# A change to a kernel

A Trainium2 kernel in Tile for eight cores. Each change is traced through the code before it is run; then its result is given, and at the end why.

## The inputs

From the reference program:

~~~python
D_MODEL = 1024
BATCH = 1
SEQ = 1024
DEPTH = 1
PLE_DIM = 256
WIDTH_A = 1024
CONV_A = 3
WIDTH_B = 1024
CONV_B = 31
N_GROUPS = 4
EXPERTS_PER_GROUP = 8
N_EXPERTS = N_GROUPS * EXPERTS_PER_GROUP
TOP_K_IN_GROUP = 2
D_EXPERT = 512
ROW_BLOCK = 128
EPS = 1e-6
IN_COLS = 3 * WIDTH_A + 2 * WIDTH_B + 2 * D_MODEL
kernel_name = "hybrid_conv_conformer_hiermoe_ple"
_drawn_inputs = setup_float32
def setup_float32(seed: int = 0) -> dict:
    key = jax.random.key(0)
    ks = jax.random.split(key, 32)
    n = lambda k, shape, s: jax.random.normal(k, shape, jnp.float32) * s
    L, D = DEPTH, D_MODEL
    return {
        "x": n(ks[0], (BATCH, SEQ, D), 1.0),
        "p": n(ks[1], (DEPTH, BATCH, SEQ, PLE_DIM), 1.0),
        "mix_norm_g": 1.0 + n(ks[2], (L, D), 0.02),
        "w_in": n(ks[3], (L, D, IN_COLS), D ** -0.5),
        "conv_a_w": n(ks[4], (L, CONV_A, WIDTH_A), CONV_A ** -0.5),
        "w_out_a": n(ks[5], (L, WIDTH_A, D), WIDTH_A ** -0.5),
        "conv_b_w": n(ks[6], (L, CONV_B, WIDTH_B), CONV_B ** -0.5),
        "conv_b_b": n(ks[7], (L, WIDTH_B), 0.02),
        "ln_b_g": 1.0 + n(ks[8], (L, WIDTH_B), 0.02),
        "ln_b_b": n(ks[9], (L, WIDTH_B), 0.02),
        "w_out_b": n(ks[10], (L, WIDTH_B, D), WIDTH_B ** -0.5),
        "b_gate": n(ks[11], (L, 2 * D), 0.02),
        "w_o": n(ks[12], (L, D, D), D ** -0.5),
        "ffn_norm_g": 1.0 + n(ks[13], (L, D), 0.02),
        "w_router_group": n(ks[14], (L, D, N_GROUPS), D ** -0.5),
        "b_router_group": n(ks[15], (L, N_GROUPS), 0.01),
        "w_router_expert": n(ks[16], (L, D, N_EXPERTS), D ** -0.5),
        "b_router_expert": n(ks[17], (L, N_EXPERTS), 0.01),
        "w_exp_gate": n(ks[18], (L, N_EXPERTS, D, D_EXPERT), D ** -0.5),
        "w_exp_up": n(ks[19], (L, N_EXPERTS, D, D_EXPERT), D ** -0.5),
        "w_exp_down": n(ks[20], (L, N_EXPERTS, D_EXPERT, D), D_EXPERT ** -0.5),
        "ple_norm_g": 1.0 + n(ks[21], (L, D), 0.02),
        "w_ple_gate": n(ks[22], (L, D, D), D ** -0.5),
        "w_ple_proj": n(ks[23], (L, PLE_DIM, D), PLE_DIM ** -0.5),
        "final_norm_g": 1.0 + n(ks[24], (D,), 0.02),
    }
def setup_float32(seed=0):
    import zlib
    import numpy as np
    out = dict(_drawn_inputs(seed))
    spreads = {}
    factors = {'conv_b_b': 3.19,
     'ln_b_g': 4.443,
     'ln_b_b': 10.896,
     'b_gate': 4.237,
     'b_router_group': 64.0,
     'b_router_expert': 20.176,
     'ple_norm_g': 64.0,
     'final_norm_g': 8.122,
     'ffn_norm_g': 3.361}
    for name, (base, spread) in spreads.items():
        noise = np.random.default_rng([zlib.crc32(name.encode()), seed]).standard_normal(out[name].shape)
        drawn = base * np.exp(spread * noise) if base else spread * noise
        out[name] = __import__('jax').numpy.asarray(drawn.astype(out[name].dtype))
    for name, factor in factors.items():
        out[name] = (out[name] * factor).astype(out[name].dtype)
    return out
def setup_inputs():
    return {k: jnp.asarray(v).astype(jnp.bfloat16) for k, v in setup_float32(0).items()}
~~~

## The kernel

This version passes the check below. Parts that the changes do not touch are left out, as marked.

~~~python
import concourse.bass as bass
import concourse.tile as tile
from concourse import mybir
from concourse.kernels.custom_comms.operand import get_peer_info
from concourse.libnrt import PhysicalAddress, logical_to_physical_core_id
F32 = mybir.dt.float32
I32 = mybir.dt.int32
F16 = mybir.dt.float16
BF = mybir.dt.bfloat16
ALU = mybir.AluOpType
ACTF = mybir.ActivationFunctionType
AX = mybir.AxisListType
GROUPS = [list(range(8))]
MESH8 = ("core_a", "core_b", "hbm")
def input_shard_spec():
    return {
        "p": (None, None, MESH8, None),
        "conv_a_w": (None, None, MESH8),
        "conv_b_w": (None, None, MESH8),
        "conv_b_b": (None, MESH8),
    }
def kernel(tc, ins, outs):
    nc = tc.nc
    out = outs[0]
    V, S, G, PE = nc.vector, nc.scalar, nc.gpsimd, nc.tensor
# ... lines 26 to 28 left out
    with es:
# ... lines 30 to 32 left out
        work = es.enter_context(tc.sbuf_pool(name="work", bufs=2))
        es2 = ExitStack()
        early = es2.enter_context(tc.sbuf_pool(name="early", bufs=1))
        ps = es.enter_context(tc.psum_pool(name="ps", bufs=3))
        psa = es.enter_context(tc.psum_pool(name="psa", bufs=1))
        dram = es.enter_context(tc.tile_pool(name="dram", bufs=1, space=bass.MemoryType.DRAM))
        x_d = ins["x"]
        idf = const.tile([128, 128], F32, name="idf")
        G.memset(idf[:], 0.0)
        G.affine_select(out=idf[:], in_=idf[:], compare_op=ALU.not_equal, fill=1.0, base=0,
                        pattern=[[-1, 128]], channel_multiplier=1)
        idb = const.tile([128, 128], BF, name="idb")
        V.tensor_copy(out=idb[:], in_=idf[:])
        onesf = const.tile([128, 128], F32, name="onesf")
        V.memset(onesf[:], 1.0)
        onesh = const.tile([128, 128], F16, name="onesh")
        V.memset(onesh[:], 1.0)
        onesb = const.tile([128, 128], BF, name="onesb")
        V.memset(onesb[:], 1.0)
        lnb = const.tile([128, 128], BF, name="lnb")
        G.memset(lnb[:], -1.0)
        G.affine_select(out=lnb[:], in_=lnb[:], compare_op=ALU.is_gt, fill=0.0, base=0,
                        pattern=[[-1, 128]], channel_multiplier=1)
        iot = const.tile([128, 512], F16, name="iot")
        G.iota(iot[:], pattern=[[1, 512]], base=1, channel_multiplier=0, allow_small_or_imprecise_dtypes=True)
        G.memset(iot[:, 511:512], -5000.0)
        tok1 = const.tile([128, 8], F32, name="tok1")
        G.iota(tok1[:], pattern=[[128, 8]], base=1, channel_multiplier=1, allow_small_or_imprecise_dtypes=True)
        Hd = dram.tile([1024, 1024], BF, name="Hd")
        Yd = dram.tile([1024, 1024], BF, name="Yd")
        epst = const.tile([128, 1], F32, name="epst")
        V.memset(epst[:], 1e-6)
        warm = const.tile([128, 1], F32, name="warm")
        S.activation(out=warm[:], in_=onesf[:, 0:1], func=ACTF.Square)
        neghalf = const.tile([128, 1], F32, name="neghalf")
        V.memset(neghalf[:], -0.5)
        prg = early.tile([8, 128], BF, name="prg")
        prf = early.tile([8, 128], BF, name="prf")
        nc.gpsimd.dma_start(out=prf[:], in_=ins["ffn_norm_g"][0, :].rearrange("(k p) -> k p", p=128))
        nc.scalar.dma_start(out=prg[:], in_=ins["mix_norm_g"][0, :].rearrange("(k p) -> k p", p=128))
        xall = big.tile([128, 8, 1024], BF, name="xall", tag="S2")
        xt = [xall[:, b, :] for b in range(8)]
        win = big.tile([128, 7, 8, 128], BF, name="win", tag="S3")
        w_in = ins["w_in"]
        def load_x(hf, j):
            js = slice(j * 256, (j + 1) * 256)
            nc.sync.dma_start(out=xall[:, hf * 4:hf * 4 + 4, js],
                              in_=x_d[0, hf * 512:(hf + 1) * 512, js].rearrange("(b p) c -> p b c", p=128))
        def load_w(part, k0=0, k1=8):
            nc.sync.dma_start(
                out=win[:, part, k0:k1, :],
                in_=w_in[0, k0 * 128:k1 * 128, bass.ds(pid * 128 + part * 1024, 128)].rearrange("(k p) c -> p k c", p=128))
# ... lines 85 to 93 left out
        crow = early.tile([8, 4, 128], BF, name="crow", tag="sph", bufs=2)
# ... lines 95 to 97 left out
        prm = early.tile([32, 128], BF, name="prm")
# ... lines 99 to 107 left out
        wr = const.tile([128, 8, 36], BF, name="wr")
        nc.gpsimd.dma_start(out=wr[:, :, 0:4], in_=ins["w_router_group"][0, :, :].rearrange("(k p) c -> p k c", p=128))
        nc.gpsimd.dma_start(out=wr[:, :, 4:36], in_=ins["w_router_expert"][0, :, :].rearrange("(k p) c -> p k c", p=128))
        brb = const.tile([128, 36], BF, name="brb")
        nc.gpsimd.dma_start(out=brb[:, 0:4], in_=ins["b_router_group"][0:1, :].broadcast_to((128, 4)))
        nc.gpsimd.dma_start(out=brb[:, 4:36], in_=ins["b_router_expert"][0:1, :].broadcast_to((128, 32)))
        DEP = mybir.DependencyInfo(mybir.DependencyClass.Sync, mybir.DependencyReason.DATA)
        bulk = []
        def bload(out, in_):
            i = nc.sync.dma_start(out=out, in_=in_)
            if len(bulk) >= 3:
                tc.add_manual_dep(i.ins, bulk[-3].ins.name, DEP, reason="at most three bulk loads in flight")
            bulk.append(i)
        def keep_warm(n):
            pw_ = psa.tile([128, 512], F32, name="pw_", tag="ln2")
            for _ in range(n):
                PE.matmul(pw_[:], onesh[:], onesh[:].unsqueeze(1).broadcast_to((128, 4, 128)), start=True, stop=True)
        keep_warm(8)
        pq_ = ps.tile([128, 8], BF, name="pq_", tag="tp")
        PE.transpose(pq_[:], prg[:], idb[0:8, 0:8])
        gmix = const.tile([128, 8], F32, name="gmix")
        V.tensor_copy(out=gmix[:], in_=pq_[:])
        pows = []
        def rstd_of(ss, name, n=1):
            ms = work.tile([128, n], F32, name=name + "m", tag=f"ms{n}")
            V.tensor_scalar(out=ms[:], in0=ss, scalar1=1.0 / 1024, scalar2=1e-6, op0=ALU.mult, op1=ALU.add)
            r = work.tile([128, n], F32, name=name + "r", tag=f"rs{n}")
            pows.append(G.tensor_tensor(out=r[:], in0=ms[:], in1=neghalf[:].broadcast_to((128, n)), op=ALU.pow))
            return r
        ms = tc.manual_schedule(engines={mybir.EngineType.PE})
        ms.__enter__()
        hhi = big.tile([128, 8, 1024], F16, name="hhi", tag="S0")
        hlo = big.tile([128, 8, 1024], F16, name="hlo", tag="S1")
        Rb = early.tile([128, 1024], F32, name="Rb")
        def load_t(hf, k):
            hs = slice(hf * 512, (hf + 1) * 512)
            tp = ps.tile([128, 512], BF, name="tp", tag="tp")
            for b in range(4):
                PE.transpose(tp[:, b * 128:(b + 1) * 128], xall[:, hf * 4 + b, k * 128:(k + 1) * 128], idb[:])
            a_ = S.activation(out=hhi[:, k, hs], in_=tp[:], func=ACTF.Copy, scale=gmix[:, k:k + 1])
            v_ = V.scalar_tensor_tensor(out=hlo[:, k, hs], in0=tp[:], scalar=gmix[:, k:k + 1],
                                        in1=hhi[:, k, hs], op0=ALU.mult, op1=ALU.subtract)
            return a_, v_
        def load_r(hf, last):
            ss = work.tile([128, 4], F32, name="ssx")
            with tc.issue_after(last[0].ins), tc.issue_after(last[1].ins):
                load_sq(hf, ss, (0, 2), S)
                load_sq(hf, ss, (1, 3), V)
            return rstd_of(ss[:], "x", 4)
        def load_sq(hf, ss, bs, eng):
            for b in bs:
                sq = work.tile([128, 1024], BF, name="sq", tag="w2k", bufs=5)
                if eng is S:
                    S.activation(out=sq[:], in_=xt[hf * 4 + b], func=ACTF.Square, accum_out=ss[:, b:b + 1])
                else:
                    eng.scalar_tensor_tensor(out=sq[:], in0=xt[hf * 4 + b], scalar=1.0, in1=xt[hf * 4 + b],
                                             op0=ALU.mult, op1=ALU.mult, accum_out=ss[:, b:b + 1])
        def bcast_r(hf, r):
            pb = ps.tile([128, 512], F32, name="pb", tag="tp")
            for b in range(4):
                dg = work.tile([128, 128], F32, name="dg", bufs=2)
                V.tensor_scalar(out=dg[:], in0=idf[:], scalar1=r[:, b:b + 1], scalar2=None, op0=ALU.mult)
                PE.matmul(pb[:, b * 128:(b + 1) * 128], onesf[:], dg[:], start=True, stop=True)
            S.activation(out=Rb[:, hf * 512:(hf + 1) * 512], in_=pb[:], func=ACTF.Copy)
        UW = 1056
        u2 = early.tile([128, 2, UW + 4], F16, name="u2", tag="u2")
        V.memset(u2[:, :, 0:30], 0.0)
        V.memset(u2[:, :, 1054:UW + 4], 0.0)
        us_ = big.tile([128, 4, 2, UW], F16, name="us_", tag="S2")
        sendA = early.tile([128, 8, 128], F32, name="sendA", tag="sA")
        sendG = early.tile([128, 8, 2, 128], F32, name="sendG")
        sendB = early.tile([128, 8, 128], F32, name="sendB", tag="sB")
        s = early.tile([128, 1026], F32, name="s", tag="s")
        V.memset(s[:, 0:2], 0.0)
        def proj(part, h, before=None, into=None):
            p_ = into if into is not None else ps.tile([128, 512], F32, name=f"pj{part}", tag="mm", bufs=3)
            for k in range(8):
                if before:
                    before(k)
                PE.matmul(p_[:], win[:, part, k, :], hhi[:, k, h * 512:(h + 1) * 512], start=(k == 0), stop=False)
                PE.matmul(p_[:], win[:, part, k, :], hlo[:, k, h * 512:(h + 1) * 512], start=False, stop=(k == 7))
            return p_
        def scaled(p_, h, name):
            t = work.tile([128, 512], F32, name=name, tag="w2k", bufs=5)
            V.tensor_tensor(out=t[:], in0=p_[:], in1=Rb[:, h * 512:(h + 1) * 512], op=ALU.mult)
            return t
        def proj_u(h, pcg, pcv):
            us = slice(30 + h * 512, 30 + (h + 1) * 512)
            th = scaled(pcg, h, "th")
            S.activation(out=th[:], in_=th[:], func=ACTF.Tanh, scale=0.5)
            tv = scaled(pcv, h, "tv")
            V.scalar_tensor_tensor(out=tv[:], in0=th[:], scalar=1.0, in1=tv[:], op0=ALU.add, op1=ALU.mult)
            S.activation(out=u2[:, 0, us], in_=tv[:], func=ACTF.Copy)
            V.tensor_tensor(out=u2[:, 1, us], in0=tv[:], in1=u2[:, 0, us], op=ALU.subtract)
        def stack_u(h):
            lo, hi = (0, 539) if h == 0 else (539, UW)
            for c in range(4):
                for j in range(4):
                    (nc.gpsimd if j == 3 else nc.sync).dma_start(out=us_[32 * j:32 * j + 32, c, :, lo:hi],
                                                                 in_=u2[32 * c:32 * c + 32, :, lo + j:hi + j])
        def proj_s(h, before=None):
            acs = scaled(proj(1, h, before), h, "acs")
            V.tensor_tensor(out=acs[:], in0=acs[:], in1=Rb[:, h * 512:(h + 1) * 512], op=ALU.mult)
            pax = proj(2, h)
            V.tensor_tensor(out=s[:, 2 + h * 512:2 + (h + 1) * 512], in0=acs[:], in1=pax[:], op=ALU.mult)
        def conv_b(h):
            pc = ps.tile([128, 512], F32, name="pc", tag="mm", bufs=3)
            for m in range(8):
                for q in range(2):
                    for c in range(4):
                        o = h * 512 + 4 * m
                        PE.matmul(pc[32 * c:32 * c + 32, :], ws[:, c, m, :], us_[:, c, q, o:o + 512],
                                  start=(m == 0 and q == 0), stop=(m == 7 and q == 1))
            S.activation(out=sendB[:, 4 * h:4 * h + 4, :], in_=pc[:].rearrange("p (b t) -> p b t", t=128),
                         func=ACTF.Identity, bias=par[:, 3:4])
        def a2a(dst, src, pat, stream):
            with tc.collective(replica_groups=GROUPS, shared_outs=[dst], sems=1, stream=stream) as cc:
                (rs,) = cc.sems
                cc.remote_dma_broadcast_einops(dst, src, remote_sem=rs, rearrange=pat)
                cc.wait_inc(rs, 16, acquire=[dst])
        def allgather(dst, src, pat, stream):
            with tc.collective(replica_groups=GROUPS, shared_outs=[dst], sems=1, stream=stream) as cc:
                (rs,) = cc.sems
                cc.remote_dma_broadcast_einops(dst, src, remote_sem=rs, repeat=pat)
                cc.wait_inc(rs, 16, acquire=[dst])
        def proj_ab(h):
            c1 = work.tile([128, 512], F32, name="c1", tag="w2k", bufs=5)
            V.tensor_scalar(out=c1[:], in0=s[:, 2 + h * 512:2 + h * 512 + 512], scalar1=par[:, 2:3], scalar2=None, op0=ALU.mult)
            V.scalar_tensor_tensor(out=c1[:], in0=s[:, 1 + h * 512:1 + h * 512 + 512], scalar=par[:, 1:2], in1=c1[:],
                                   op0=ALU.mult, op1=ALU.add)
            V.scalar_tensor_tensor(out=c1[:], in0=s[:, h * 512:h * 512 + 512], scalar=par[:, 0:1], in1=c1[:],
                                   op0=ALU.mult, op1=ALU.add)
            tb = scaled(proj(0, h), h, "tb")
            V.tensor_tensor(out=sendA[:, 4 * h:4 * h + 4, :], in0=c1[:].rearrange("p (b t) -> p b t", t=128),
                            in1=tb[:].rearrange("p (b t) -> p b t", t=128), op=ALU.mult)
        def proj_g(h, js=(0, 1)):
            for j in js:
                tg = scaled(proj(5 + j, h), h, "tg")
                S.activation(out=sendG[:, 4 * h:4 * h + 4, j, :], in_=tg[:].rearrange("p (b t) -> p b t", t=128),
                             func=ACTF.Tanh, scale=0.5, bias=hbias[:, j:j + 1])
        recvA = early.tile([128, 8, 128], F32, name="recvA")
        recvG = early.tile([128, 8, 2, 128], F32, name="recvG")
        recvB = early.tile([128, 8, 128], F32, name="recvB")
# ... lines 251 to 256 left out
        v1 = proj(3, 1, into=psa.tile([128, 512], F32, name="pjv", tag="ln2"), before=lambda k: bcast_r(0, r0) if k == 4 else None)
# ... lines 258 to 260 left out
        proj_s(0, before=lambda k: bcast_r(1, r1) if k == 4 else None)
        proj_u(1, c1_, v1)
        stack_u(1)
        pp = ps.tile([128, 32], BF, name="pp", tag="tp")
        PE.transpose(pp[:], prm[:], idb[0:32, 0:32])
        par = const.tile([128, 32], F32, name="par")
        V.tensor_copy(out=par[:], in_=pp[:])
        hbias = const.tile([128, 2], F32, name="hbias")
        V.tensor_scalar(out=hbias[:], in0=par[:, 4:6], scalar1=0.5, scalar2=None, op0=ALU.mult)
        LNG, LNB = 6, 14
        cro = early.tile([8, 4, 4, 32], BF, name="cro", tag="sph", bufs=2)
        with tc.issue_after(l1[-1][1].ins):
            V.tensor_copy(out=cro[:], in_=crow[:].rearrange("m j (c i) -> m c j i", c=4))
        pf_ = ps.tile([128, 8], BF, name="pf_", tag="tp")
        PE.transpose(pf_[:], prf[:], idb[0:8, 0:8])
        gffT = const.tile([128, 8], F32, name="gffT")
        V.tensor_copy(out=gffT[:], in_=pf_[:])
        wrf = const.tile([128, 8, 36], F32, name="wrf")
        V.tensor_tensor(out=wrf[:], in0=wr[:], in1=gffT[:].unsqueeze(2).broadcast_to((128, 8, 36)), op=ALU.mult)
        pw = ps.tile([128, 4, 8], BF, name="pw", tag="tp")
        for c in range(4):
            PE.transpose(pw[:, c, :], cro[:, c, :, :].rearrange("m j i -> m (j i)"), idb[0:8, 0:8])
        wst = early.tile([128, 4, 8], BF, name="wst")
        V.tensor_copy(out=wst[:], in_=pw[:])
        dmask = early.tile([128, 32], F32, name="dmask")
        V.tensor_reduce(out=dmask[:], in_=idf[:].rearrange("p (j i) -> p i j", i=32), axis=AX.X, op=ALU.add)
        ws = early.tile([128, 4, 8, 32], F16, name="ws")
        V.scalar_tensor_tensor(out=ws[:].rearrange("p c m i -> p (c m) i"),
                               in0=wst[:].rearrange("p c m -> p (c m)").unsqueeze(2).broadcast_to((128, 32, 32)), scalar=0.5,
                               in1=dmask[:].unsqueeze(1).broadcast_to((128, 32, 32)), op0=ALU.mult, op1=ALU.mult)
        wbig = {}
        for n, tg_ in (("w_out_b", "S4"), ("w_out_a", "S5"), ("w_o", "S6")):
            wbig[n] = big.tile([128, 8, 1024], BF, name=n, tag=tg_)
# ... lines 294 to 300 left out
        ucth = early.tile([128, 8, 128], F16, name="ucth", tag="sph", bufs=2)
        S.activation(out=ucth[:], in_=recvB[:], func=ACTF.Copy)
        proj_ab(1)
        pm = psa.tile([128, 128], F32, name="pm", tag="ln")
# ... lines 305 to 307 left out
        mu = work.tile([128, 128], F32, name="mu", bufs=1)
        V.tensor_scalar(out=mu[:], in0=pm[:], scalar1=1.0 / 1024, scalar2=None, op0=ALU.mult)
        dd = early.tile([128, 8, 128], F32, name="dd", tag="u2")
        V.tensor_tensor(out=dd[:], in0=recvB[:], in1=mu[:].unsqueeze(1).broadcast_to((128, 8, 128)), op=ALU.subtract)
        sqb = early.tile([128, 8, 128], F32, name="sqb", tag="sB")
        S.activation(out=sqb[:], in_=dd[:], func=ACTF.Square)
        proj_g(0, (0,))
        pv = psa.tile([128, 128], F32, name="pv", tag="ln")
# ... lines 316 to 320 left out
        wpp = act.tile([128, 2, 1024], BF, name="wpp")
        nc.sync.dma_start(out=wpp[:], in_=ins["w_ple_proj"][0, :, :].rearrange("(k p) c -> p k c", p=128))
        xown = act.tile([128, 1024], BF, name="xown")
        nc.sync.dma_start(out=xown[:], in_=x_d[0, bass.ds(pid * 128, 128), :])
        pown = act.tile([128, 256], BF, name="pown")
        nc.sync.dma_start(out=pown[:], in_=ins["p"][0, 0, :, :])
        zt = work.tile([128, 1024], BF, name="zt", tag="w2k", bufs=5)
# ... lines 328 to 331 left out
        def load_gu(wt, e):
            for j, n in enumerate(("w_exp_gate", "w_exp_up")):
                for q in range(2):
                    bload(wt[:, j, 4 * q:4 * q + 4, :],
                          ins[n][0, bass.ds(pid + 8 * e, 1), 512 * q:512 * q + 512, :].rearrange("o (k p) c -> p (o k) c", p=128))
        for e in range(4):
            wt = big.tile([128, 2, 8, 512], BF, name=f"wgu{e}", tag=f"S{(2, 3, 0, 1)[e]}")
            load_gu(wt, e)
            wgu.append(wt)
        gff = const.tile([128, 1024], BF, name="gff")
        nc.sync.dma_start(out=gff[:], in_=ins["ffn_norm_g"][0:1, :].broadcast_to((128, 1024)))
        gple = const.tile([128, 1024], BF, name="gple")
        nc.sync.dma_start(out=gple[:], in_=ins["ple_norm_g"][0:1, :].broadcast_to((128, 1024)))
        gfin = const.tile([128, 1024], BF, name="gfin")
        nc.sync.dma_start(out=gfin[:], in_=ins["final_norm_g"][:].unsqueeze(0).broadcast_to((128, 1024)))
        def split(src, nm):
            hi = early.tile([128, 8, 128], F16, name=nm + "h", tag="sph", bufs=2)
            lo = early.tile([128, 8, 128], F16, name=nm + "l", tag="spl", bufs=2)
            S.activation(out=hi[:], in_=src, func=ACTF.Copy)
            V.tensor_tensor(out=lo[:], in0=src, in1=hi[:], op=ALU.subtract)
            return hi, lo
        def ymat(w, hi, lo, hb):
            py = ps.tile([128, 4, 128], F32, name="py", tag="mm", bufs=3)
            for db in range(4):
                for r in range(8):
                    wsl = wbig[w][:, r, (hb * 4 + db) * 128:(hb * 4 + db + 1) * 128]
                    PE.matmul(py[:, db, :], wsl, hi[:, r, :], start=(r == 0), stop=False)
                    PE.matmul(py[:, db, :], wsl, lo[:, r, :], start=False, stop=(r == 7))
            return py
        var = work.tile([128, 128], F32, name="var", bufs=1)
        S.activation(out=var[:], in_=pv[:], func=ACTF.Sqrt, scale=1.0 / 1024, bias=epst[:])
        rsb = work.tile([128, 128], F32, name="rsb", bufs=1)
        V.reciprocal(out=rsb[:], in_=var[:])
        V.tensor_tensor(out=dd[:], in0=dd[:], in1=rsb[:].unsqueeze(1).broadcast_to((128, 8, 128)), op=ALU.mult)
        ubf = early.tile([128, 8, 128], F32, name="ubf", tag="sB")
# ... lines 367 to 369 left out
        yb = early.tile([128, 8, 128], F32, name="yb", tag="s")
# ... lines 371 to 374 left out
        mh = early.tile([128, 8, 128], F16, name="mgh", tag="sph", bufs=2)
        ml = early.tile([128, 8, 128], F16, name="mgl", tag="spl", bufs=2)
        mg = early.tile([128, 8, 128], F32, name="mg", tag="sA")
# ... lines 378 to 385 left out
        def load_down(q, dep=None):
            wt = big.tile([128, 2, 4, 1024], BF, name=f"wdn{q}", tag=f"S{4 + q}")
            for j in range(2):
                for u in range(2):
                    bload(wt[:, j, 2 * u:2 * u + 2, :],
                          ins["w_exp_down"][0, bass.ds(pid + 8 * (2 * q + j), 1), 256 * u:256 * u + 256, :].rearrange("o (k p) c -> p (o k) c", p=128))
                    if dep is not None:
                        tc.add_manual_dep(bulk[-1].ins, dep.ins.name, DEP, reason="behind the exchanges")
            wdn.append(wt)
        tpp = ps.tile([128, 2, 128], BF, name="tpp", tag="tp")
        for k in range(2):
            PE.transpose(tpp[:, k, :], pown[:, k * 128:(k + 1) * 128], idb[:])
        pT = act.tile([128, 2, 128], BF, name="pT")
        V.tensor_copy(out=pT[:], in_=tpp[:])
        load_down(0)
        x2 = act.tile([128, 1024], F32, name="x2")
        po = [ps.tile([128, 512], F32, name="po", tag="mm", bufs=3) for h in range(2)]
# ... lines 403 to 413 left out
        x2g = late.tile([128, 1024], F32, name="x2g", tag="ah", bufs=2)
        ss2 = work.tile([128, 2], F32, name="ss2")
        x2T = late.tile([128, 8, 128], F32, name="x2T", tag="ah", bufs=2)
        for h in range(2):
            junk = work.tile([128, 512], BF, name="junk", tag="w2k", bufs=5)
            S.activation(out=junk[:], in_=x2[:, h * 512:(h + 1) * 512], func=ACTF.Square, accum_out=ss2[:, h:h + 1])
            V.tensor_tensor(out=x2g[:, h * 512:(h + 1) * 512], in0=x2[:, h * 512:(h + 1) * 512], in1=gff[:, h * 512:(h + 1) * 512], op=ALU.mult)
            tq = ps.tile([128, 4, 128], F32, name="tq", tag="tp")
# ... lines 422 to 427 left out
        ss2s = work.tile([128, 1], F32, name="ss2s")
        V.tensor_tensor(out=ss2s[:], in0=ss2[:, 0:1], in1=ss2[:, 1:2], op=ALU.add)
        r2 = rstd_of(ss2s[:], "f")
        h2b = late.tile([128, 1024], BF, name="h2b", tag="rw", bufs=4)
        for h in range(2):
            V.tensor_scalar(out=h2b[:, h * 512:(h + 1) * 512], in0=x2g[:, h * 512:(h + 1) * 512], scalar1=r2[:], scalar2=None, op0=ALU.mult)
        Gall = act.tile([128, 8, 4], F32, name="Gall")
        HC = 512
        ces = ExitStack()
        cc = ces.enter_context(tc.collective(replica_groups=GROUPS, shared_outs=[Hd[:], Gall[:]], sems=3, stream="H"))
        cc.remote_dma_broadcast_einops(Hd[:, 0:HC], h2b[:, 0:HC], remote_sem=cc.sems[0], repeat="R p f -> S (R p) f")
        pr = ps.tile([128, 36], F32, name="pr", tag="tp")
        for k in range(8):
            PE.matmul(pr[:], x2T[:, k, :], wrf[:, k, :], start=(k == 0), stop=(k == 7))
        lg = work.tile([128, 36], F32, name="lg")
        V.scalar_tensor_tensor(out=lg[:], in0=pr[:], scalar=r2[:], in1=brb[:], op0=ALU.mult, op1=ALU.add)
        gm = work.tile([128, 1], F32, name="gm")
        V.reduce_max(out=gm[:], in_=lg[:, 0:4], axis=AX.X)
        ngm = work.tile([128, 1], F32, name="ngm")
        V.tensor_scalar(out=ngm[:], in0=gm[:], scalar1=-1.0, scalar2=None, op0=ALU.mult)
        eg = work.tile([128, 4], F32, name="eg")
        gs = work.tile([128, 1], F32, name="gs")
        S.activation(out=eg[:], in_=lg[:, 0:4], func=ACTF.Exp, bias=ngm[:], accum_out=gs[:])
        pen = work.tile([128, 4], F32, name="pen")
        V.tensor_scalar(out=pen[:], in0=lg[:, 0:4], scalar1=gm[:], scalar2=-1e30, op0=ALU.is_lt, op1=ALU.mult)
        el = work.tile([128, 4, 8], F32, name="el")
        V.tensor_tensor(out=el[:], in0=lg[:, 4:36].rearrange("p (g e) -> p g e", e=8),
                        in1=pen[:].unsqueeze(2).broadcast_to((128, 4, 8)), op=ALU.add)
        elf = el[:].rearrange("p g e -> p (g e)")
        t8 = work.tile([128, 8], F32, name="t8")
        V.max(out=t8[:], in_=elf)
        nv1 = work.tile([128, 1], F32, name="nv1")
        V.tensor_scalar(out=nv1[:], in0=t8[:, 0:1], scalar1=-1.0, scalar2=None, op0=ALU.mult)
        ex = work.tile([128, 32], F32, name="ex")
        S.activation(out=ex[:], in_=elf, func=ACTF.Exp, bias=nv1[:])
        wm = work.tile([128, 32], F32, name="wm")
        den = work.tile([128, 1], F32, name="den")
        V.scalar_tensor_tensor(out=wm[:], in0=elf, scalar=t8[:, 1:2], in1=ex[:], op0=ALU.is_ge, op1=ALU.mult, accum_out=den[:])
        V.tensor_tensor(out=den[:], in0=den[:], in1=gs[:], op=ALU.mult)
        V.reciprocal(out=den[:], in_=den[:])
        Gw = act.tile([128, 8, 4], F32, name="Gw")
        gw_ = V.tensor_scalar(out=Gw[:].rearrange("p e g -> p g e"), in0=wm[:].rearrange("p (g e) -> p g e", e=8),
                        scalar1=den[:], scalar2=None, op0=ALU.mult)
        sdum = work.tile([128, 1], F32, name="sdum")
        sd_ = S.activation(out=sdum[:], in_=ex[:, 0:1], func=ACTF.Silu)
        cc.remote_dma_broadcast_einops(Gall[:], Gw[:], remote_sem=cc.sems[1], rearrange="R P S F -> S P R F")
        cc.remote_dma_broadcast_einops(Hd[:, HC:1024], h2b[:, HC:1024], remote_sem=cc.sems[2], repeat="R p f -> S (R p) f")
        cc.wait_inc(cc.sems[1], 16, acquire=[Gall[:]])
        cc.wait_inc(cc.sems[0], 16, acquire=[Hd[:, 0:HC]])
        cc.wait_inc(cc.sems[2], 16, acquire=[Hd[:, HC:1024]])
        ces.close()
        Mgb = work.tile([128, 4, 8], BF, name="Mgb")
        V.tensor_scalar(out=Mgb[:], in0=Gall[:].rearrange("p b g -> p g b"), scalar1=0.0, scalar2=None, op0=ALU.is_gt)
        Mf = Mgb[:].rearrange("p g b -> p (g b)")
        ptot = ps.tile([128, 32], F32, name="ptot", tag="tp")
        PE.matmul(ptot[:], onesb[:], Mf, start=True, stop=True)
        ppre = ps.tile([128, 32], F32, name="ppre", tag="tp")
        PE.matmul(ppre[:], lnb[:], Mf, start=True, stop=True)
        tot = work.tile([128, 32], F32, name="tot")
        V.tensor_copy(out=tot[:], in_=ptot[:])
        incl = work.tile([128, 32], F32, name="incl")
        V.tensor_tensor_scan(out=incl[:], data0=onesf[:, 0:32], data1=tot[:], initial=0.0, op0=ALU.mult, op1=ALU.add)
        slot = work.tile([128, 8], F32, name="slot")
        slw = work.tile([128, 32], F32, name="slw")
        V.tensor_tensor(out=slw[:], in0=incl[:], in1=ppre[:], op=ALU.add)
        V.tensor_tensor(out=slw[:], in0=slw[:], in1=Mf, op=ALU.mult)
        V.tensor_reduce(out=slot[:], in_=slw[:].rearrange("p (g b) -> p b g", g=4), axis=AX.X, op=ALU.add)
        excl = work.tile([128, 32], F32, name="excl")
        gsum = work.tile([128, 8], F32, name="gsum")
        V.tensor_reduce(out=gsum[:], in_=Gall[:], axis=AX.X, op=ALU.add)
        vals = work.tile([128, 8, 4], F16, name="vals")
        V.tensor_copy(out=vals[:, :, 0], in_=tok1[:])
        V.tensor_copy(out=vals[:, :, 1], in_=gsum[:])
        V.tensor_tensor(out=vals[:, :, 2], in0=gsum[:], in1=vals[:, :, 1], op=ALU.subtract)
        NCH = 3
        ivf = work.tile([1, 2, NCH, 4], F32, name="ivf")
        iv = act.tile([1, 2 * NCH * 4 + 1], I32, name="iv")
        G.tensor_tensor(out=excl[:], in0=incl[:], in1=tot[:], op=ALU.subtract)
        for c in range(NCH):
            for w_, src in ((0, excl[0:1, 0:32:8]), (1, incl[0:1, 7:32:8])):
                G.tensor_scalar(out=ivf[:, w_, c, :], in0=src, scalar1=-511.0 * c, scalar2=0.0, op0=ALU.add, op1=ALU.max)
        G.tensor_scalar(out=ivf[:], in0=ivf[:], scalar1=511.0, scalar2=None, op0=ALU.min)
        G.tensor_tensor(out=ivf[:, 1], in0=ivf[:, 1], in1=ivf[:, 0], op=ALU.subtract)
        G.tensor_scalar(out=ivf[:, 1], in0=ivf[:, 1], scalar1=1.0, scalar2=None, op0=ALU.max)
        G.tensor_copy(out=iv[:, 0:24], in_=ivf[:].rearrange("p w c g -> p (w c g)"))
        G.tensor_copy(out=iv[:, 24:25], in_=incl[0:1, 31:32])
        ET = mybir.EngineType
        hTs = late.tile([128, 8, 1024], BF, name="hTs")
        Pm = [ps.tile([128, 512], F32, name=f"Pm{q}", tag="mm") for q in range(3)]
        Pm += [psa.tile([128, 512], F32, name=f"Pl{q}", tag="ln" if q == 0 else "ln2") for q in range(2)]
        SG = [work.tile([128, 2, 512], BF, name=f"SG{q}", tag="w2k", bufs=5) for q in range(3)]
        cnt = [0, 5]
        def pbank():
            cnt[0] += 1
            return Pm[cnt[0] % cnt[1]]
        yTs = big.tile([128, 8, 1024], BF, name="yTs", tag="S6")
        with tc.issue_after(pows[-1].ins):
            for k in range(8):
                G.memset(yTs[:, k, 0:512], 0.0)
        with tc.issue_after(sd_.ins):
            for t_ in SG:
                S.activation(out=t_[:].rearrange("p j (a b) -> p (j a) b", b=128), in_=onesb[:].unsqueeze(1).broadcast_to((128, 8, 128)),
                             func=ACTF.Copy, scale=0.0)
        def chunk(c):
            slc = slot
            if c:
                slc = work.tile([128, 8], F32, name="slc")
                V.tensor_scalar(out=slc[:], in0=slot[:], scalar1=-511.0 * c, scalar2=None, op0=ALU.add)
            oh = late.tile([128, 8, 512], F16, name="oh", tag="oh")
            for b in range(8):
                V.tensor_scalar(out=oh[:, b, :], in0=iot[:], scalar1=slc[:, b:b + 1], scalar2=None, op0=ALU.is_equal)
            pi = ps.tile([128, 4, 4], F32, name="pi", tag="tp")
            for b in range(8):
                for i in range(4):
                    PE.matmul(pi[:, i, 0:3], oh[:, b, i * 128:(i + 1) * 128], vals[:, b, 0:3], start=(b == 0 and i == 0), stop=(b == 7 and i == 3))
            idxs = work.tile([128, 4], I32, name="idxs")
            V.tensor_scalar(out=idxs[:], in0=pi[:, :, 0], scalar1=-1.0, scalar2=None, op0=ALU.add)
            idxg = work.tile([128, 4], I32, name="idxg")
            V.tensor_scalar(out=idxg[:], in0=pi[:, :, 0], scalar1=-1.0, scalar2=0.0, op0=ALU.add, op1=ALU.max)
            wsl = work.tile([128, 4], F32, name="wsl")
            V.tensor_copy(out=wsl[:], in_=pi[:, :, 1])
            w_ = V.tensor_tensor(out=wsl[:], in0=wsl[:], in1=pi[:, :, 2], op=ALU.add)
            yE = late.tile([128, 8, 512], BF, name="yE", tag="oh")
            with tc.issue_after(w_.ins):
                V.memset(yE[:], 0.0)
                if c == 0:
                    V.memset(hTs[:, :, 512:1024], 0.0)
            _, vn = nc.values_load_multi_w_load_instructions(iv[0:1, 12 + 4 * c:16 + 4 * c], engines=[ET.PE, ET.Activation, ET.DVE], min_val=1, max_val=511,
                                                                skip_runtime_bounds_check_because="clamped to this range above")
            _, vb = nc.values_load_multi_w_load_instructions(iv[0:1, 4 * c:4 * c + 4], engines=[ET.DVE, ET.Pool], min_val=0, max_val=511,
                                                                skip_runtime_bounds_check_because="clamped to this range above")
            for i in range(4):
                rw = late.tile([128, 1024], BF, name="rw", tag="rw", bufs=4)
                G.indirect_dma_start(out=rw[:], out_offset=None, in_=Hd[:, :],
                                     in_offset=bass.IndirectOffsetOnAxis(ap=idxg[:, i:i + 1], axis=0))
                tpx = ps.tile([128, 8, 128], BF, name="tpx", tag="tp")
                for k in range(8):
                    PE.transpose(tpx[:, k, :], rw[:, k * 128:(k + 1) * 128], idb[:])
                if i % 2:
                    V.tensor_copy(out=hTs[:, :, i * 128:(i + 1) * 128], in_=tpx[:])
                else:
                    S.activation(out=hTs[:, :, i * 128:(i + 1) * 128], in_=tpx[:], func=ACTF.Copy)
            pes = [PE.shape_register(g) for g in range(4)]
            dvs = [V.shape_register(g) for g in range(4)]
# ... lines 572 to 577 left out
            def window(g):
                if c == 0 and g == 0:
                    hEs[g] = hTs
                    return
                hEs[g] = late.tile([128, 8, 512], BF, name="hE", tag="hE", bufs=2)
                hx = (V if g < 2 else G).tensor_copy(out=hEs[g][:], in_=hTs[:, :, bass.ds(vb[g], 512)])
                if c == 0 and g == 1:
                    load_down(1, hx)
            def gate_up(g):
# ... lines 587 to 589 left out
                ah = late.tile([128, 4, 512], BF, name="ah", tag="ah", bufs=2)
# ... lines 591 to 607 left out
            def down(g):
                ah = ahs[g]
                yo = yTs if (c == 0 and g == 0) else yE
                for db in range(8):
                    py = pbank()
                    for ft in range(4):
                        PE.matmul(py[:].shape_from_register(pes[g]), wdn[g // 2][:, g % 2, ft, db * 128:(db + 1) * 128],
                                  ah[:, ft, :].shape_from_register(pes[g]), start=(ft == 0), stop=(ft == 3))
                    if db % 2 == 0:
                        V.tensor_copy(out=yo[:, db, 0:512].shape_from_register(dvs[g]), in_=py[:].shape_from_register(dvs[g]))
                    else:
                        S.activation(out=yo[:, db, 0:512].shape_from_register(acs_[g]), in_=py[:].shape_from_register(acs_[g]), func=ACTF.Copy)
                    if yo is yE and db in ((3, 5, 6, 7) if g == 3 else (3, 7)):
                        d0 = db if db == 6 or g == 3 and db == 7 else db - 1 if db == 5 else db - 3
                        V.tensor_copy(out=yTs[:, d0:db + 1, bass.ds(vb[g], 512)], in_=yE[:, d0:db + 1, :])
            window(0)
            window(1)
# ... lines 625 to 637 left out
            for i in range(4):
                tpo = ps.tile([128, 8, 128], BF, name="tpo", tag="tp")
                for k in range(8):
                    PE.transpose(tpo[:, k, :], yTs[:, k, i * 128:(i + 1) * 128], idb[:])
                yr = late.tile([128, 1024], BF, name="yr", tag="rw", bufs=4)
                tpf = tpo[:].rearrange("p k t -> p (k t)")
                if i != 1:
                    V.tensor_scalar(out=yr[:], in0=tpf, scalar1=wsl[:, i:i + 1], scalar2=None, op0=ALU.mult)
                else:
                    S.activation(out=yr[:], in_=tpf, func=ACTF.Copy, scale=wsl[:, i:i + 1])
                sc_ = G.indirect_dma_start(out=Yd[:, :], out_offset=bass.IndirectOffsetOnAxis(ap=idxs[:, i:i + 1], axis=0),
                                     in_=yr[:], in_offset=None, bounds_check=1023, oob_is_err=False)
                for o_ in scs:
                    tc.declare_no_dep(sc_.ins, o_.ins, reason="every token has at most one slot on this core")
# ... lines 652 to 656 left out
        pq = [psa.tile([128, 512], F32, name=f"pq{h}", tag="ln" if h == 0 else "ln2") for h in range(2)]
# ... lines 658 to 662 left out
        def load_ple():
            for q in range(4):
                bload(wpg[:, 2 * q:2 * q + 2, :], ins["w_ple_gate"][0, q * 256:(q + 1) * 256, :].rearrange("(k p) c -> p k c", p=128))
        load_ple()
        Z = big.tile([128, 8, 1024], BF, name="Z", tag="S3")
        QS = [slice(q * 256, (q + 1) * 256) for q in range(4)]
        zes = ExitStack()
        cc = zes.enter_context(tc.collective(replica_groups=GROUPS, shared_outs=[Z[:]], sems=4, stream="Z"))
# ... lines 671 to 682 left out
        wb = work.tile([128, 1], BF, name="wb")
# ... lines 684 to 690 left out
        pqh = late.tile([128, 1024], F32, name="pqh", tag="oh")
        for h in range(2):
            S.activation(out=pqh[:, h * 512:(h + 1) * 512], in_=pq[h][:], func=ACTF.Copy, scale=0.5)
        ss3 = work.tile([128, 4], F32, name="ss3")
        hp = late.tile([128, 1024], BF, name="hp", tag="rw", bufs=4)
        hpT = late.tile([128, 8, 128], BF, name="hpT", tag="rw", bufs=4)
        junk = late.tile([128, 1024], BF, name="junk", tag="hE", bufs=2)
        xg = late.tile([128, 1024], F32, name="xg", tag="hE", bufs=2)
        pgg = []
        pwt = ps.tile([128, 512], F32, name="pwt", tag="tp")
        def warm_pe(n):
            for _ in range(n):
                PE.matmul(pwt[:], onesb[:], wb[:].broadcast_to((128, 512)), start=True, stop=True)
        def combine(q):
            pz = ps.tile([128, 256], F32, name="pz", tag="mm" if q < 2 else "tp")
            for r in range(8):
                PE.matmul(pz[:], idb[:], Z[:, r, QS[q]], start=(r == 0), stop=(r == 7))
            V.tensor_tensor(out=x2[:, QS[q]], in0=x2[:, QS[q]], in1=pz[:], op=ALU.add)
            V.tensor_tensor(out=hp[:, QS[q]], in0=x2[:, QS[q]], in1=gple[:, QS[q]], op=ALU.mult)
            S.activation(out=junk[:, QS[q]], in_=x2[:, QS[q]], func=ACTF.Square, accum_out=ss3[:, q:q + 1])
        def hp_t(q):
            tp3 = ps.tile([128, 2, 128], BF, name="tp3", tag="tp")
            for k in range(2):
                PE.transpose(tp3[:, k, :], hp[:, (2 * q + k) * 128:(2 * q + k + 1) * 128], idb[:])
            if q % 2 == 0:
                S.activation(out=hpT[:, 2 * q:2 * q + 2, :], in_=tp3[:], func=ACTF.Copy)
            else:
                V.tensor_copy(out=hpT[:, 2 * q:2 * q + 2, :], in_=tp3[:])
        def ple_gate(ks):
            for h in range(2):
                for k in ks:
                    PE.matmul(pgg[h][:], hpT[:, k, :], wpg[:, k, h * 512:(h + 1) * 512], start=(k == 0), stop=(k == 7))
        mrs = []
        def mean_rstd(ss, four, name):
            sc = work.tile([128, 4], F32, name=name + "s", tag="mrs")
            m_ = work.tile([128, 1], F32, name=name + "m", tag="mrm")
            mrs.append(V.tensor_scalar(out=sc[:], in0=ss[:], scalar1=four / 1024, scalar2=four * 0.25e-6, op0=ALU.mult, op1=ALU.add, accum_out=m_[:]))
            r = work.tile([128, 1], F32, name=name + "r", tag="mrr")
            G.tensor_tensor(out=r[:], in0=m_[:], in1=neghalf[:], op=ALU.pow)
            return r
# ... lines 731 to 735 left out
        pgg = [ps.tile([128, 512], F32, name=f"pgg{h}", tag="mm") for h in range(2)]
# ... lines 737 to 748 left out
        ss4 = work.tile([128, 4], F32, name="ss4")
        for q in range(4):
            tg = work.tile([128, 256], F32, name="tg", tag="w2k", bufs=5)
# ... lines 752 to 760 left out
        ofin = late.tile([128, 1024], BF, name="ofin", tag="rw", bufs=4)
        oall = big.tile([128, 8, 1024], BF, name="oall", tag="S0")
        HS = [slice(h * 512, (h + 1) * 512) for h in range(2)]
        V.tensor_scalar(out=ofin[:, HS[0]], in0=xg[:, HS[0]], scalar1=r4[:], scalar2=None, op0=ALU.mult)
        S.activation(out=ofin[:, HS[1]], in_=xg[:, HS[1]], func=ACTF.Copy, scale=r4[:])
# ... lines 766 to 787 left out
~~~

## The check

Each version is built for the chip and then run in the instruction-level simulator with its race detector on. The run must end, and the outputs must be finite and agree with the reference within bounds. A version can fail by a data race, a semaphore race, a deadlock, NaN or inf, wrong values, a read of memory that it has not written, or a refusal by the build. The simulator fills memory that was never written with NaN and refuses most reads of bytes that still belong to an earlier tile. Tile gives a tile its slot at its first write; tiles of one tag take their slots in the order in which the code first writes them, while other ready work may be reordered; a deadlock over slots is found when the kernel is built.

## Change 1, to the kernel above

~~~diff
--- before.py
+++ after.py
@@ -443,13 +443,13 @@
         V.scalar_tensor_tensor(out=lg[:], in0=pr[:], scalar=r2[:], in1=brb[:], op0=ALU.mult, op1=ALU.add)
         gm = work.tile([128, 1], F32, name="gm")
         V.reduce_max(out=gm[:], in_=lg[:, 0:4], axis=AX.X)
+        pen = work.tile([128, 4], F32, name="pen")
+        V.tensor_scalar(out=pen[:], in0=lg[:, 0:4], scalar1=gm[:], scalar2=-1e30, op0=ALU.is_lt, op1=ALU.mult)
         ngm = work.tile([128, 1], F32, name="ngm")
         V.tensor_scalar(out=ngm[:], in0=gm[:], scalar1=-1.0, scalar2=None, op0=ALU.mult)
         eg = work.tile([128, 4], F32, name="eg")
         gs = work.tile([128, 1], F32, name="gs")
         S.activation(out=eg[:], in_=lg[:, 0:4], func=ACTF.Exp, bias=ngm[:], accum_out=gs[:])
-        pen = work.tile([128, 4], F32, name="pen")
-        V.tensor_scalar(out=pen[:], in0=lg[:, 0:4], scalar1=gm[:], scalar2=-1e30, op0=ALU.is_lt, op1=ALU.mult)
         el = work.tile([128, 4, 8], F32, name="el")
         V.tensor_tensor(out=el[:], in0=lg[:, 4:36].rearrange("p (g e) -> p g e", e=8),
                         in1=pen[:].unsqueeze(2).broadcast_to((128, 4, 8)), op=ALU.add)
@@ -463,11 +463,9 @@
         wm = work.tile([128, 32], F32, name="wm")
         den = work.tile([128, 1], F32, name="den")
         V.scalar_tensor_tensor(out=wm[:], in0=elf, scalar=t8[:, 1:2], in1=ex[:], op0=ALU.is_ge, op1=ALU.mult, accum_out=den[:])
-        V.tensor_tensor(out=den[:], in0=den[:], in1=gs[:], op=ALU.mult)
-        V.reciprocal(out=den[:], in_=den[:])
         Gw = act.tile([128, 8, 4], F32, name="Gw")
-        gw_ = V.tensor_scalar(out=Gw[:].rearrange("p e g -> p g e"), in0=wm[:].rearrange("p (g e) -> p g e", e=8),
-                        scalar1=den[:], scalar2=None, op0=ALU.mult)
+        gw_ = G.tensor_scalar(out=Gw[:].rearrange("p e g -> p g e"), in0=wm[:].rearrange("p (g e) -> p g e", e=8),
+                        scalar1=den[:], scalar2=gs[:], op0=ALU.divide, op1=ALU.divide)
         sdum = work.tile([128, 1], F32, name="sdum")
         sd_ = S.activation(out=sdum[:], in_=ex[:, 0:1], func=ACTF.Silu)
         cc.remote_dma_broadcast_einops(Gall[:], Gw[:], remote_sem=cc.sems[1], rearrange="R P S F -> S P R F")
@@ -479,20 +477,20 @@
         Mgb = work.tile([128, 4, 8], BF, name="Mgb")
         V.tensor_scalar(out=Mgb[:], in0=Gall[:].rearrange("p b g -> p g b"), scalar1=0.0, scalar2=None, op0=ALU.is_gt)
         Mf = Mgb[:].rearrange("p g b -> p (g b)")
-        ptot = ps.tile([128, 32], F32, name="ptot", tag="tp")
-        PE.matmul(ptot[:], onesb[:], Mf, start=True, stop=True)
-        ppre = ps.tile([128, 32], F32, name="ppre", tag="tp")
-        PE.matmul(ppre[:], lnb[:], Mf, start=True, stop=True)
-        tot = work.tile([128, 32], F32, name="tot")
-        V.tensor_copy(out=tot[:], in_=ptot[:])
-        incl = work.tile([128, 32], F32, name="incl")
-        V.tensor_tensor_scan(out=incl[:], data0=onesf[:, 0:32], data1=tot[:], initial=0.0, op0=ALU.mult, op1=ALU.add)
+        Cb = work.tile([128, 32], BF, name="Cb")
+        V.tensor_tensor_scan(out=Cb[:], data0=onesb[:, 0:32], data1=Mf, initial=0.0, op0=ALU.mult, op1=ALU.add)
+        psl = ps.tile([128, 32], F32, name="psl", tag="tp")
+        PE.matmul(psl[:], lnb[:], Mf, start=True, stop=False)
+        PE.matmul(psl[:], onesb[:], Cb[:], start=False, stop=True)
+        pinc = ps.tile([128, 32], F32, name="pinc", tag="tp")
+        PE.matmul(pinc[:], onesb[:], Cb[:], start=True, stop=True)
         slot = work.tile([128, 8], F32, name="slot")
         slw = work.tile([128, 32], F32, name="slw")
-        V.tensor_tensor(out=slw[:], in0=incl[:], in1=ppre[:], op=ALU.add)
-        V.tensor_tensor(out=slw[:], in0=slw[:], in1=Mf, op=ALU.mult)
+        V.tensor_tensor(out=slw[:], in0=psl[:], in1=Mf, op=ALU.mult)
         V.tensor_reduce(out=slot[:], in_=slw[:].rearrange("p (g b) -> p b g", g=4), axis=AX.X, op=ALU.add)
-        excl = work.tile([128, 32], F32, name="excl")
+        inc5 = work.tile([1, 5], F32, name="inc5")
+        G.memset(inc5[:], 0.0)
+        S.activation(out=inc5[:, 1:5], in_=pinc[0:1, 7:32:8], func=ACTF.Copy)
         gsum = work.tile([128, 8], F32, name="gsum")
         V.tensor_reduce(out=gsum[:], in_=Gall[:], axis=AX.X, op=ALU.add)
         vals = work.tile([128, 8, 4], F16, name="vals")
@@ -502,15 +500,14 @@
         NCH = 3
         ivf = work.tile([1, 2, NCH, 4], F32, name="ivf")
         iv = act.tile([1, 2 * NCH * 4 + 1], I32, name="iv")
-        G.tensor_tensor(out=excl[:], in0=incl[:], in1=tot[:], op=ALU.subtract)
         for c in range(NCH):
-            for w_, src in ((0, excl[0:1, 0:32:8]), (1, incl[0:1, 7:32:8])):
+            for w_, src in ((0, inc5[:, 0:4]), (1, inc5[:, 1:5])):
                 G.tensor_scalar(out=ivf[:, w_, c, :], in0=src, scalar1=-511.0 * c, scalar2=0.0, op0=ALU.add, op1=ALU.max)
         G.tensor_scalar(out=ivf[:], in0=ivf[:], scalar1=511.0, scalar2=None, op0=ALU.min)
         G.tensor_tensor(out=ivf[:, 1], in0=ivf[:, 1], in1=ivf[:, 0], op=ALU.subtract)
         G.tensor_scalar(out=ivf[:, 1], in0=ivf[:, 1], scalar1=1.0, scalar2=None, op0=ALU.max)
         G.tensor_copy(out=iv[:, 0:24], in_=ivf[:].rearrange("p w c g -> p (w c g)"))
-        G.tensor_copy(out=iv[:, 24:25], in_=incl[0:1, 31:32])
+        G.tensor_copy(out=iv[:, 24:25], in_=inc5[:, 4:5])
         ET = mybir.EngineType
         hTs = late.tile([128, 8, 1024], BF, name="hTs")
         Pm = [ps.tile([128, 512], F32, name=f"Pm{q}", tag="mm") for q in range(3)]
@@ -534,16 +531,21 @@
                 slc = work.tile([128, 8], F32, name="slc")
                 V.tensor_scalar(out=slc[:], in0=slot[:], scalar1=-511.0 * c, scalar2=None, op0=ALU.add)
             oh = late.tile([128, 8, 512], F16, name="oh", tag="oh")
-            for b in range(8):
-                V.tensor_scalar(out=oh[:, b, :], in0=iot[:], scalar1=slc[:, b:b + 1], scalar2=None, op0=ALU.is_equal)
+            for b in range(7):
+                if b == 6:
+                    S.activation(out=oh[:, b, :], in_=iot[:], func=ACTF.Abs, scale=-1.0, bias=slc[:, b:b + 1])
+                    S.activation(out=oh[:, b, :], in_=oh[:, b, :], func=ACTF.Relu, scale=-1.0, bias=onesf[:, 0:1])
+                else:
+                    V.tensor_scalar(out=oh[:, b, :], in0=iot[:], scalar1=slc[:, b:b + 1], scalar2=None, op0=ALU.is_equal)
+            G.tensor_scalar(out=oh[:, 7, :], in0=iot[:], scalar1=slc[:, 7:8], scalar2=None, op0=ALU.is_equal)
             pi = ps.tile([128, 4, 4], F32, name="pi", tag="tp")
-            for b in range(8):
+            for b in (0, 1, 2, 3, 6, 4, 5, 7):
                 for i in range(4):
                     PE.matmul(pi[:, i, 0:3], oh[:, b, i * 128:(i + 1) * 128], vals[:, b, 0:3], start=(b == 0 and i == 0), stop=(b == 7 and i == 3))
+            idxg = work.tile([128, 4], I32, name="idxg")
+            V.tensor_scalar(out=idxg[:], in0=pi[:, :, 0], scalar1=-1.0, scalar2=0.0, op0=ALU.add, op1=ALU.max)
             idxs = work.tile([128, 4], I32, name="idxs")
             V.tensor_scalar(out=idxs[:], in0=pi[:, :, 0], scalar1=-1.0, scalar2=None, op0=ALU.add)
-            idxg = work.tile([128, 4], I32, name="idxg")
-            V.tensor_scalar(out=idxg[:], in0=pi[:, :, 0], scalar1=-1.0, scalar2=0.0, op0=ALU.add, op1=ALU.max)
             wsl = work.tile([128, 4], F32, name="wsl")
             V.tensor_copy(out=wsl[:], in_=pi[:, :, 1])
             w_ = V.tensor_tensor(out=wsl[:], in0=wsl[:], in1=pi[:, :, 2], op=ALU.add)
@@ -560,10 +562,20 @@
                 rw = late.tile([128, 1024], BF, name="rw", tag="rw", bufs=4)
                 G.indirect_dma_start(out=rw[:], out_offset=None, in_=Hd[:, :],
                                      in_offset=bass.IndirectOffsetOnAxis(ap=idxg[:, i:i + 1], axis=0))
+                if i == 3:
+                    for q in range(2):
+                        tpx = ps.tile([128, 4, 128], BF, name="tpx", tag="tp")
+                        for k in range(4):
+                            PE.transpose(tpx[:, k, :], rw[:, (4 * q + k) * 128:(4 * q + k + 1) * 128], idb[:])
+                        if q:
+                            V.tensor_copy(out=hTs[:, 4:8, i * 128:(i + 1) * 128], in_=tpx[:])
+                        else:
+                            S.activation(out=hTs[:, 0:4, i * 128:(i + 1) * 128], in_=tpx[:], func=ACTF.Copy)
+                    continue
                 tpx = ps.tile([128, 8, 128], BF, name="tpx", tag="tp")
                 for k in range(8):
                     PE.transpose(tpx[:, k, :], rw[:, k * 128:(k + 1) * 128], idb[:])
-                if i % 2:
+                if i == 1:
                     V.tensor_copy(out=hTs[:, :, i * 128:(i + 1) * 128], in_=tpx[:])
                 else:
                     S.activation(out=hTs[:, :, i * 128:(i + 1) * 128], in_=tpx[:], func=ACTF.Copy)
@@ -636,15 +648,26 @@
             down(2)
             down(3)
             for i in range(4):
-                tpo = ps.tile([128, 8, 128], BF, name="tpo", tag="tp")
-                for k in range(8):
-                    PE.transpose(tpo[:, k, :], yTs[:, k, i * 128:(i + 1) * 128], idb[:])
                 yr = late.tile([128, 1024], BF, name="yr", tag="rw", bufs=4)
-                tpf = tpo[:].rearrange("p k t -> p (k t)")
-                if i != 1:
-                    V.tensor_scalar(out=yr[:], in0=tpf, scalar1=wsl[:, i:i + 1], scalar2=None, op0=ALU.mult)
+                if i in (0, 3):
+                    for q in range(2):
+                        tpo = ps.tile([128, 4, 128], BF, name="tpo", tag="tp")
+                        for k in range(4):
+                            PE.transpose(tpo[:, k, :], yTs[:, 4 * q + k, i * 128:(i + 1) * 128], idb[:])
+                        tpf = tpo[:].rearrange("p k t -> p (k t)")
+                        if q == 1:
+                            V.tensor_scalar(out=yr[:, 512:1024], in0=tpf, scalar1=wsl[:, i:i + 1], scalar2=None, op0=ALU.mult)
+                        else:
+                            S.activation(out=yr[:, 0:512], in_=tpf, func=ACTF.Copy, scale=wsl[:, i:i + 1])
                 else:
-                    S.activation(out=yr[:], in_=tpf, func=ACTF.Copy, scale=wsl[:, i:i + 1])
+                    tpo = ps.tile([128, 8, 128], BF, name="tpo", tag="tp")
+                    for k in range(8):
+                        PE.transpose(tpo[:, k, :], yTs[:, k, i * 128:(i + 1) * 128], idb[:])
+                    tpf = tpo[:].rearrange("p k t -> p (k t)")
+                    if i != 1:
+                        V.tensor_scalar(out=yr[:], in0=tpf, scalar1=wsl[:, i:i + 1], scalar2=None, op0=ALU.mult)
+                    else:
+                        S.activation(out=yr[:], in_=tpf, func=ACTF.Copy, scale=wsl[:, i:i + 1])
                 sc_ = G.indirect_dma_start(out=Yd[:, :], out_offset=bass.IndirectOffsetOnAxis(ap=idxs[:, i:i + 1], axis=0),
                                      in_=yr[:], in_offset=None, bounds_check=1023, oob_is_err=False)
                 for o_ in scs:
~~~

### Trace

1. The diff, in order.
 - Router: `pen` moves above `ngm`. The product `den*gs` and the reciprocal go. `Gw` is now written by `G.tensor_scalar` with two divides, by `den[:]` and `gs[:]`.
 - Slots: `ptot`, `ppre`, `tot`, `incl` and `excl` go. `Cb` (BF, scan), `psl` and `pinc` (PSUM, tag `tp`) and `inc5` [1,5] come in.
 - `ivf` and `iv[:, 24:25]` read `inc5`.
 - One-hot: `oh[:, 6]` by two ACT instructions, `oh[:, 7]` by Pool, the matmul order becomes (0,1,2,3,6,4,5,7), and `idxg` comes before `idxs`.
 - Gather: block 3 uses two half `tpx` tiles, and block 1 alone of the whole blocks is copied by V.
 - Output: blocks 0 and 3 use two half `tpo` tiles, read by S and V.

2. Moving `pen`. It reads `lg` and `gm`, both written above it. It writes a tile read by `el` below. No name is used before it is assigned. Closed.

3. Does `Gw` keep its value? Before: wm times 1/(den*gs). Now: (wm/den)/gs. `den` comes from `accum_out=den[:]` of the V instruction, `gs` from the Exp's `accum_out=gs[:]`. Both are F32 [128,1], so the equal-dtype rule for two pointer scalars is met. `den` includes exp(0)=1 for the top expert, and `gs` likewise includes exp(0)=1, so neither divisor is zero. Unselected entries give 0/den/gs = 0, so the later `is_gt 0.0` mask is unchanged. All operands are SBUF tiles, so Pool's lack of a PSUM port does not matter. Sends of `Gw` are traced accesses, so they wait on Pool in place of DVE. Selected weights stay positive. That hunk holds, apart from the legality of `divide` on Pool, about which the Trainium skill does not say; Pool here already runs `pow`.

4. Is `Cb` exact in BF? `Mf` is 0 or 1, 32 columns in (g, b) order. The scan computes state = 1*state + Mf. Each column is at most 32, and BF holds integers to 256 exactly. Inputs `onesb[:, 0:32]` and `Mf` are both [128,32] BF in SBUF from partition 0, so the different-quadrant hang does not arise. The output is a prefix sum in BF; whether the builder objects to that as low-precision accumulation is not shown by the printed lines. It remains a small build risk.

5. Do the matmuls reproduce `incl` and `ppre`? Ones-transpose times Cb gives, for column j, the sum over partitions of the prefix sums, which equals the prefix of column totals: `incl[j]`. `psl` first takes `lnb` times Mf with start=True, stop=False, then `onesb` times Cb with start=False, stop=True on the same 32 columns. By the Trainium skill's page on PSUM, the first matmul clears the bank's bits and sets its own, and the second adds where they are set. No other group opens in that bank between: `pinc` is another tile of tag `tp`, so another bank. Result: incl+ppre, as before. Values stay integers up to 1024 in FP32.

6. `slw` = psl * Mf: one PSUM input, one SBUF input, which VectorE may take. The row for partition p, g=0, b=0 with 3 hits, the second at p, gives 3 - 1 = 2, the one-based slot. Fine.

7. `inc5`. `G.memset` writes columns 0..4, then S writes 1:5 from `pinc[0:1, 7:32:8]`, columns 7, 15, 23, 31. Is the order of the two writes fixed? They overlap in one tile, so Tile places a dependency from the memset to the activation. Columns 0:4 are then 0, incl[7], incl[15], incl[23]. The old `excl[0:1, 0:32:8]` was incl-tot at 0, 8, 16, 24, which is the same four numbers. `inc5[:, 1:5]` equals the old `incl[0:1, 7:32:8]`, and `inc5[:, 4:5]` equals incl[31]. Shapes [1,4] match `ivf[:, w_, c, :]`. Pool reads SBUF only, where PSUM would have been illegal. All five bytes groups are written before being read.

8. Removed names. `incl`, `excl`, `tot` have no other printed reader. `gw_` and left-out lines inside chunk cannot be checked.

9. One-hot by ACT, b=6. First: Abs(-iot + slc), FP32 inside, F16 out. `iot` is 1..511 in columns 0..510, and -5000 in column 511. First trip c=0 with slot 0 (no hit): the distances are 1..511 and 5000; Relu(1-d)=0 everywhere. Slot 200: column 199 gives 0, then 1; neighbours give 1, then 0. Slot 1024, c=0: distances at least 513. c=2: slc = slot-1022, ranging -1022..2; distances are up to 1533, exact in F16 below 2048, and column 511 gives 3978 to 5002, whose rounding still leaves Relu at 0. So the values equal `is_equal`. The ACT page lists relu and abs as filler in every table set, so no function is missing. The second activation reads and writes the same bytes as its own input, elementwise at the same address, and its read of the first's output is tracked.

10. b=7 on Pool: `iot` F16, scalar `slc[:, 7:8]` F32, output F16 to a disjoint 512-column slice. PE waits on it. In-order Pool work before the gathers does not need anything from the gathers, so no cycle forms.

11. Matmul order into `pi`: first is b=0, i=0 with start=True; last is b=7, i=3 with stop=True. Every region is touched first after the clear, so b=0 overwrites, and b=1,2,3,6,4,5,7 add. b=6 and b=7 each occur once. Sums unchanged.

12. `idxg` and `idxs` only swap; each has its own tag. Both read `pi`.

13. Gather tiles. For i=3, q=0 takes k 0..3 into hTs[:, 0:4, 384:512]; q=1 takes k 4..7 into hTs[:, 4:8, 384:512]. `rw` columns (4q+k)*128 run 0..1023. The `continue` skips only the whole-block code. Could tag `tp` with three slots starve? Sequence pi, tpx0, tpx1, tpx2, tpx3a, tpx3b: tpx3a needs the slot of an earlier tile whose reader on S or V depends on nothing later on PE. No cycle. Each half is 1 KiB of a bank.

14. Output tiles. i=0: `tpo` a is read by S into yr[:, 0:512], `tpo` b by V into yr[:, 512:1024]; two banks, disjoint bytes. i=1 goes to S whole, i=2 to V whole, i=3 as 0. Each scatter reads all 1024 columns after both writers. The `rw` tag still gets one yr per block, in the same order. S and V meet in no bank: each half has its own tile.

15. Weighing. No race, no unwritten byte and no altered value was found; the left-out parts of chunk do not touch the changed lines as printed. What remains is a possible build refusal over the BF scan output or Pool's two divides. The riskiest new access is the read of `inc5`, closed by `G.memset(inc5[:], 0.0)` before the S write of columns 1:5. The forecast is that the version passes.

Verdict before the run: it passes the check (chance of passing: 87 in 100).

### Result

The version was refused by the build.

~~~text
AssertionError: tensor_scalar on nc.gpsimd: op0=divide and op1=divide must each be one of bypass, add, subtract, mult, max, min, is_equal, is_gt, is_ge, is_le, is_lt, the Pool engine's TENSOR_SCALAR op set (neuron-cc: NCC_IXCG966 "Instruction engine check failed (Pool)"; a bit-vector op pair is a Vector-engine-only form there, NCC_IBIR766). not_equal and the bit-vector ops run on nc.vector.tensor_scalar; divide, pow, mod and abs_max on neither engine's tensor_scalar
~~~

## Trying a fix

The build refuses the new `gw_ = G.tensor_scalar(...)`: both `op0=ALU.divide` and `op1=ALU.divide` lie outside the Pool TENSOR_SCALAR set that the message lists. Steps 3 and 15 raised this as a risk and then let it pass, because Pool already runs `pow`. That `pow` is a `tensor_tensor` in `rstd_of`, a different instruction, and the message excludes `pow` from `tensor_scalar` too. Moving the line back to V would not help, since divide is on neither engine's `tensor_scalar`. The change deleted `V.reciprocal(out=den[:], in_=den[:])`, which had let a legal `mult` do the job. The repair can supply 1/den and 1/gs before Pool's instruction. Two V reciprocals do so, keep `Gw` on Pool with two pointer scalars, and leave the product `den*gs` removed. The other printed Pool `tensor_scalar` lines use `add`, `max`, `min` and `is_equal`, all listed.

~~~diff
--- before.py
+++ after.py
@@ -463,8 +463,10 @@
         wm = work.tile([128, 32], F32, name="wm")
         den = work.tile([128, 1], F32, name="den")
+        V.reciprocal(out=gs[:], in_=gs[:])
         V.scalar_tensor_tensor(out=wm[:], in0=elf, scalar=t8[:, 1:2], in1=ex[:], op0=ALU.is_ge, op1=ALU.mult, accum_out=den[:])
+        V.reciprocal(out=den[:], in_=den[:])
         Gw = act.tile([128, 8, 4], F32, name="Gw")
         gw_ = G.tensor_scalar(out=Gw[:].rearrange("p e g -> p g e"), in0=wm[:].rearrange("p (g e) -> p g e", e=8),
-                        scalar1=den[:], scalar2=gs[:], op0=ALU.divide, op1=ALU.divide)
+                        scalar1=den[:], scalar2=gs[:], op0=ALU.mult, op1=ALU.mult)
         sdum = work.tile([128, 1], F32, name="sdum")
         sd_ = S.activation(out=sdum[:], in_=ex[:, 0:1], func=ACTF.Silu)
~~~

`mult` is in the printed Pool set. `gs` lies in 1 to 4 and `den` is at least 1, so both reciprocals are finite, and wm times both equals the old weight up to rounding. Tracked accesses order each in-place reciprocal after its accumulator and before Pool's read. No tile is added. The refusal stopped the build early, so the BF scan, the ACT one-hot or an unprinted use of `gw_` may still hide a fault; that is the main risk. Chance of passing: 85 in 100.

The patched version passed the check.

The run confirms that `mult` with both pointer scalars builds on Pool, and that the outputs stay within the bounds with the inverted `den` and `gs`; the patched version was not run on a chip. The patch cures the fault for the check. It gives up one part of the change, a chain without a reciprocal: two reciprocals stay on V, where one stood before, and overwrite `gs` and `den` in place. No run tested a single hunk alone.

## Why change 1 failed

The deciding rule comes from the assertion: each engine's `tensor_scalar` accepts its own set of ops, and divide is in neither engine's. It is raised while the instruction is being built, so values and ordering never come into it. Before the change these lines were protected because the product `den*gs` went through `V.reciprocal` and the scaling was a multiply.

On a chip. The build refuses this version, so no program exists and nothing reaches a chip.

The trace in hindsight. Step 3 reached the right line and named the doubt, "the legality of `divide` on Pool", then let the hunk hold because Pool runs `pow`. The `pow` is in `G.tensor_tensor(out=r[:], in0=ms[:]`, a different instruction, so it gave no support. Before the change, every printed Pool `tensor_scalar` of the kernel uses add, max or min, and no printed `tensor_scalar` on either engine divides. That pattern did not prove a refusal, but it left the new op pair without any precedent. Step 15 kept the risk and still ranked it below a pass at 87.

The doubt of step 4 about the BF scan output is settled: the patched version keeps `Cb` and passes. The distances of step 9 and the slot count of step 13 hold.

To carry over. When a change moves a `tensor_scalar` to another engine or gives it a new op, check that op against the set that this very instruction accepts on that engine; an op accepted in `tensor_tensor` on the same engine proves nothing for it.
